# A change to a kernel

A Trainium2 kernel in Tile. Each change is traced through the code before it is run; then its result is given, and at the end why.

## The inputs

From the reference program:

~~~python
D_MODEL = 1024
BATCH = 1
SEQ = 512
DEPTH = 1
PLE_DIM = 256
CHUNK = 128
A_GROUPS = 8
A_GROUP_DIM = D_MODEL // A_GROUPS
A_WIDTH = A_GROUPS * A_GROUP_DIM
B_HEADS = 8
B_QK_DIM = 64
B_V_DIM = 2 * B_QK_DIM
B_QK_WIDTH = B_HEADS * 2 * B_QK_DIM
B_WIDTH = B_HEADS * B_V_DIM
Q_BLOCK = 128
ROPE_THETA = 10000.0
LN_EPS = 1e-5
RMS_EPS = 1e-5
DEEPNORM_ALPHA = (2 * DEPTH) ** 0.25
DEEPNORM_BETA = (8 * DEPTH) ** -0.25
IN_SIZES = (A_WIDTH, A_WIDTH, A_WIDTH, B_QK_WIDTH, B_QK_WIDTH, B_WIDTH, B_WIDTH, D_MODEL, D_MODEL)
IN_WIDTH = sum(IN_SIZES)
IN_OFFSETS = tuple(int(o) for o in np.cumsum(IN_SIZES)[:-1])
B_V_OFFSET = 3 * A_WIDTH + 2 * B_QK_WIDTH
kernel_name = "hybrid_gmlp_diffattn_gated_deepnorm"
_drawn_inputs = setup_inputs
def setup_inputs(seed: int = 0) -> dict:
    key = jax.random.key(seed)
    ks = jax.random.split(key, 24)
    f32 = jnp.float32
    nrm = lambda k, shape, scale: jax.random.normal(k, shape, f32) * scale
    x = nrm(ks[0], (BATCH, SEQ, D_MODEL), 1.0)
    p = nrm(ks[1], (DEPTH, BATCH, SEQ, PLE_DIM), 1.0)
    offset = jax.random.randint(ks[2], (BATCH, 1), 0, 1024, dtype=jnp.int32)
    positions = offset + jnp.arange(SEQ, dtype=jnp.int32)[None, :]
    w_in = nrm(ks[3], (DEPTH, D_MODEL, IN_WIDTH), D_MODEL ** -0.5)
    w_in = w_in.at[:, :, B_V_OFFSET:B_V_OFFSET + B_WIDTH].multiply(DEEPNORM_BETA)
    a_ln_g = 1.0 + nrm(ks[4], (DEPTH, A_WIDTH), 0.05)
    a_ln_b = nrm(ks[5], (DEPTH, A_WIDTH), 0.02)
    a_w_s = nrm(ks[6], (DEPTH, A_GROUPS, CHUNK, CHUNK), CHUNK ** -0.5)
    a_b_s = 1.0 + nrm(ks[7], (DEPTH, A_GROUPS, CHUNK), 0.1)
    b_lam_q1 = nrm(ks[8], (DEPTH, B_QK_DIM), 0.1)
    b_lam_k1 = nrm(ks[9], (DEPTH, B_QK_DIM), 0.1)
    b_lam_q2 = nrm(ks[10], (DEPTH, B_QK_DIM), 0.1)
    b_lam_k2 = nrm(ks[11], (DEPTH, B_QK_DIM), 0.1)
    b_subln_g = 1.0 + nrm(ks[12], (DEPTH, B_V_DIM), 0.05)
    w_branch_a = nrm(ks[13], (DEPTH, A_WIDTH, D_MODEL), A_WIDTH ** -0.5 * DEEPNORM_BETA)
    w_branch_b = nrm(ks[14], (DEPTH, B_WIDTH, D_MODEL), B_WIDTH ** -0.5 * DEEPNORM_BETA)
    w_out = nrm(ks[15], (DEPTH, D_MODEL, D_MODEL), D_MODEL ** -0.5 * DEEPNORM_BETA)
    w_ple = nrm(ks[16], (DEPTH, PLE_DIM, D_MODEL), PLE_DIM ** -0.5 * DEEPNORM_BETA)
    w_ple_gate = nrm(ks[17], (DEPTH, D_MODEL, D_MODEL), D_MODEL ** -0.5)
    ln_g = 1.0 + nrm(ks[18], (DEPTH, D_MODEL), 0.05)
    ln_b = nrm(ks[19], (DEPTH, D_MODEL), 0.02)
    return {"x": x, "p": p, "positions": positions, "w_in": w_in,
            "a_ln_g": a_ln_g, "a_ln_b": a_ln_b, "a_w_s": a_w_s, "a_b_s": a_b_s,
            "b_lam_q1": b_lam_q1, "b_lam_k1": b_lam_k1, "b_lam_q2": b_lam_q2, "b_lam_k2": b_lam_k2,
            "b_subln_g": b_subln_g, "w_branch_a": w_branch_a, "w_branch_b": w_branch_b,
            "w_out": w_out, "w_ple": w_ple, "w_ple_gate": w_ple_gate,
            "ln_g": ln_g, "ln_b": ln_b}
def setup_inputs(seed=0):
    import zlib
    import numpy as np
    out = dict(_drawn_inputs(seed))
    spreads = {}
    factors = {'a_ln_g': 36.242,
     'a_ln_b': 64.0,
     'a_b_s': 8.0,
     'b_lam_q1': 7.441,
     'b_lam_k1': 24.402,
     'b_lam_q2': 38.399,
     'b_lam_k2': 12.436,
     'b_subln_g': 21.502,
     'ln_b': 2.847}
    for name, (base, spread) in spreads.items():
        noise = np.random.default_rng([zlib.crc32(name.encode()), seed]).standard_normal(out[name].shape)
        drawn = base * np.exp(spread * noise) if base else spread * noise
        out[name] = __import__('jax').numpy.asarray(drawn.astype(out[name].dtype))
    for name, factor in factors.items():
        out[name] = (out[name] * factor).astype(out[name].dtype)
    return out
~~~

## The kernel

This version passes the check below.

~~~python
import heapq
import math
from contextlib import ExitStack
import numpy as np
import concourse.bass as bass
import concourse.tile as tile
from concourse import mybir
from concourse._compat import with_exitstack
from concourse.masks import make_identity
F32 = mybir.dt.float32
F32R = mybir.dt.float32r
BF16 = mybir.dt.bfloat16
I32 = mybir.dt.int32
AF = mybir.ActivationFunctionType
OP = mybir.AluOpType
AX = mybir.AxisListType
P = 128
D = 1024
T = 512
KT = D // P
NT = T // P
NH = 8
DK = 64
HALF = DK // 2
PLE = 256
ALPHA = 2.0 ** 0.25
LAM_INIT = 0.2
EPS = 1e-5
BIG = 1e30
WARM = 9
GATE = 6
ASK = 14
EARLY_ASK = ("k", "q", "zb")
HIGH = (2,)
LOW = (12,)
ROPE = (2, 6, 8, 14, 18)
STACK = (14, 4)
SWAP = 172
BEGIN = 14
STRETCH = 1.0
PERIOD = (13, 16, 20, 23)
COMBINE = (10, 10, 13, 11)
TURN = (23, 24, 32, 27)
VALUES = (34, 36, 41, 41)
TAIL = (2, 14, 26, 44)
NORM = (4, 50, 148, 172)
SPLITS = {"wb": ((4, 7), (13, 16)), "": ((1, 4), (8, 12))}
BEHIND = (8, 14)
GELU = 22
SILU = (20,)
SPATIAL = (222, 22)
MAKE = (2, 26, 146, 170, 290, 314, 440, 490)
TABLES = (30, 44)
TURN_K = (8, 11, 14, 17, 20, 26, 30)
TURN_Q = (36, 40, 44, 48, 54, 60, 64)
LAMBDAS = (130, 250, 334, 344)
FIRST_GATE = 168
SUMS_OF_X = (60, 66, 76, 82, 112, 118, 98, 104)
SUMS_OF_Y = (90, 120, 150, 180, 250, 268, 286, 304)
XS = (2, 8, 30, 13)
EARLY = 1
HELD = 3
CUT_YB = (2, 6)
CUT_YA = (4, 6)
GATES_B = (14, 40, 62, 126)
RESIDUE = (30, 18)
def two_pi_parts():
    rest, parts = 2.0 * math.pi, []
    for bits in (5, 1, 7, 7):
        e = math.floor(math.log2(rest)) - bits + 1
        q = math.floor(rest / 2.0 ** e) * 2.0 ** e
        parts.append(q)
        rest -= q
    parts.append(float(np.float32(rest)))
    return parts
def feature_units(off, n):
    return [("f", [off + g * P + c for c in range(P)]) for g in range(n)]
def rope_units(off, pair):
    out = []
    for a in range(2):
        first = off + 2 * pair * P + a * HALF
        out.append(("f", [first + u * DK + r for r in range(HALF) for u in range(4)]))
    return out
def token_units(off):
    return [("t", off + c * T, kk) for c in range(2) for kk in range(4)]
UA, VA, ZA, QO, KO, VO, ZB, GA, GB = (i * D for i in range(9))
QUARTERS = {"11": (0, 1), "21": (2, 3), "12": (4, 5), "22": (6, 7)}
CHAINS = (("a", "11"), ("c", "21"), ("a", "12"), ("b", "22"), ("a", "22"), ("b", "12"), ("a", "21"))
READY = ("11", "21", 0, "22", 1, 2, 3)
MAKING = ((0, "begin", "11"), (2, "begin", "22"), (0, "add", "12"), (2, "add", "12"),
          (1, "begin", 0), (1, "add", "22"), (3, "begin", 1), (3, "add", "21"))
def plan():
    units, steps, made_of = [], [], {}
    def add(name, w, us):
        for u in us:
            steps.append((name, len(units), "", None))
            units.append((w, u))
    def quad(name, w, us):
        first, last = len(units), {}
        units.extend((w, u) for u in us)
        for chain, quarter in CHAINS:
            for j in range(2):
                steps.append((name, first + QUARTERS[quarter][j], chain, last.get((chain, j))))
                last[chain, j] = len(steps) - 1
    def ready_quad(name, w, us):
        first = len(units)
        units.extend((w, u) for u in us)
        for what in READY:
            for j in range(2):
                unit = ("sum", what, j) if isinstance(what, int) else first + QUARTERS[what][j]
                steps.append((name, unit, "xy"[j], None))
        for q, us in QUARTERS.items():
            made_of[q] = [first + u for u in us]
    cols = [c for _, u in rope_units(KO, 0) + rope_units(QO, 0) for c in u]
    add("kq", "in", [("c", cols, kk) for kk in range(4)])
    add("zb", "in", feature_units(ZB, 2))
    add("ua", "in", feature_units(UA, EARLY))
    quad("v", "in", token_units(VO))
    for p in range(1, 4):
        add("k", "in", rope_units(KO, p))
        add("q", "in", rope_units(QO, p))
        add("zb", "in", feature_units(ZB + 2 * p * P, 2))
    add("ua", "in", feature_units(UA + EARLY * P, KT - EARLY))
    add("za", "in", feature_units(ZA, 8))
    quad("va", "in", token_units(VA))
    quad("ga", "in", token_units(GA))
    quad("gb", "in", token_units(GB))
    quad("pg", "pg", token_units(0))
    add("ple", "ple", [("p", 1), ("p", 0)])
    ready_quad("wb", "b", token_units(0))
    add("wa", "a", token_units(0))
    add("out", "out", token_units(0))
    return units, steps, made_of
UNITS, STEPS, MADE_OF = plan()
FOLLOWS = {step[3]: i for i, step in enumerate(STEPS) if step[3] is not None}
def pack(ws):
    out = np.empty((len(UNITS), P, 1024), np.float32)
    for i, (w, u) in enumerate(UNITS):
        a = ws[w]
        if u[0] == "f":
            cols = u[1]
            if cols[-1] - cols[0] == P - 1:
                s = a[:, cols[0]:cols[0] + P]
            else:
                s = a[:, cols]
            out[i] = s.reshape(KT, P, P).transpose(1, 0, 2).reshape(P, 1024)
        elif u[0] in "tc":
            _, c, kk = u
            s = a[2 * kk * P:(2 * kk + 2) * P]
            s = s[:, c:c + T] if u[0] == "t" else s[:, c]
            out[i] = s.reshape(2, P, T).transpose(1, 0, 2).reshape(P, 1024)
        else:
            s = a[:, u[1] * T:(u[1] + 1) * T]
            out[i] = s.reshape(2, P, T).transpose(1, 0, 2).reshape(P, 1024)
    return out
def bcast(ap, n, parts=P):
    return bass.AP(tensor=ap.tensor, offset=ap.offset, ap=[[0, parts], [1, n]])
@with_exitstack
def hybrid_layer(ctx: ExitStack, tc: tile.TileContext, a, out: bass.AP):
    nc = tc.nc
    pe, dve, act, pool, sp = nc.tensor, nc.vector, nc.scalar, nc.gpsimd, nc.sync
    ctx.enter_context(tc.manual_schedule())
    consts = ctx.enter_context(tc.tile_pool(name="consts", bufs=1))
    wraw = ctx.enter_context(tc.tile_pool(name="wraw", bufs=3))
    wsp = ctx.enter_context(tc.tile_pool(name="wsp", bufs=4))
    big = ctx.enter_context(tc.tile_pool(name="big", bufs=1))
    psum = ctx.enter_context(tc.tile_pool(name="psum", bufs=1, space=bass.MemoryType.PSUM))
    dram = ctx.enter_context(tc.tile_pool(name="dram", bufs=1, space=bass.MemoryType.DRAM))
    def pbank(tag, bufs):
        return psum.tile([P, T], F32, tag=tag, name=f"ps_{tag}", bufs=bufs)
    def pp():
        return pbank("pp", 3)
    def main_banks():
        return [pp(), pp(), pp(), pbank("tx", 1)]
    def other_banks():
        return [pbank("sc", 2), pbank("sc", 2), pbank("tr", 1), pbank("po", 1)]
    clock = [0, 0]
    agenda = []
    def later(n, fn, *args):
        clock[1] += 1
        heapq.heappush(agenda, (clock[0] + n, clock[1], fn, args))
    def product(ps, s, m, start, stop, read_within=False):
        pe.matmul(ps, s, m, start=start, stop=stop, skip_group_check=read_within)
        clock[0] += 1
        while agenda and agenda[0][0] <= clock[0]:
            _, _, fn, args = heapq.heappop(agenda)
            fn(*args)
    def flush(within=1 << 30):
        while agenda and agenda[0][0] <= clock[0] + within:
            _, _, fn, args = heapq.heappop(agenda)
            fn(*args)
    def three(ps, s_h, s_l, m_h, m_l, first, last, read_within=False):
        product(ps, s_h, m_h, first, False, read_within)
        product(ps, s_h, m_l, False, False, read_within)
        product(ps, s_l, m_h, False, last, read_within)
    W = a["w"]
    raw, split = {}, {}
    cursor = [0]
    def cut(h, l, x, alone=False):
        if alone:
            dve.tensor_copy(h, x)
        else:
            act.activation(h, x, AF.Copy)
        dve.tensor_tensor(out=l, in0=x, in1=h.bitcast(F32), op=OP.subtract)
    sums = []
    wsd = dram.tile([4, 2, P, 1024], F32, name="wsd")
    def weights(unit):
        return W[unit] if isinstance(unit, int) else wsd[unit[1], unit[2]]
    def make_sums(at):
        def step(n, what, of, j):
            source = weights(("sum", of, j) if isinstance(of, int) else MADE_OF[of][j])
            if what == "add":
                pool.dma_start(out=wsd[n, j], in_=source, accum_op=OP.add, max_dma_last_dim=4096)
            else:
                sp.dma_start(out=wsd[n, j], in_=source)
        for i, (n, what, of) in enumerate(MAKING):
            for j in range(2):
                later(at[i] + 12 * j, step, n, what, of, j)
    def load(u, pieces=1, first=sp):
        if u >= len(STEPS) or u in raw or STEPS[u][3] is not None:
            return
        _, unit, chain, _ = STEPS[u]
        if chain == "a" or chain == "x":
            if not sums:
                return
            r = sums[0]()
        else:
            r = wraw.tile([P, 1024], F32, name="wr", tag="wr")
        n = 1024 // pieces
        raw[u] = r
        for j in range(pieces):
            queue = sp if j else first
            queue.dma_start(out=r[:, j * n:(j + 1) * n], in_=weights(unit)[:, j * n:(j + 1) * n])
            yield
    def follow(u):
        if u in FOLLOWS:
            raw[FOLLOWS[u]] = raw[u]
            pool.dma_start(out=raw[u], in_=W[STEPS[FOLLOWS[u]][1]], accum_op=OP.add)
    def parts_of(u):
        h = wsp.tile([P, 1024], F32R, name="wh", tag="wh")
        l = wsp.tile([P, 1024], F32R, name="wl", tag="wl")
        split[u] = (h, l)
        return h, l
    def prep(u, pieces=1):
        if u < len(STEPS) and u not in split:
            run(load(u))
            h, l = parts_of(u)
            n = 1024 // pieces
            for j in range(pieces):
                s = slice(j * n, (j + 1) * n)
                cut(h[:, s], l[:, s], raw[u][:, s])
                yield
            follow(u)
    def spread(u, high=HIGH[0], low=LOW[0]):
        if u >= len(STEPS) or u in split:
            return
        h, l = parts_of(u)
        def high_part():
            act.activation(h, raw[u], AF.Copy)
        def low_part():
            dve.tensor_tensor(out=l, in0=raw[u], in1=h.bitcast(F32), op=OP.subtract)
            follow(u)
        later(high, high_part)
        later(low, low_part)
    def next_unit(name):
        u = cursor[0]
        assert STEPS[u][0] == name, (STEPS[u][0], name)
        cursor[0] += 1
        for g in (prep(u), prep(u + 1), prep(u + 2), load(u + 3), load(u + 4), load(u + 5)):
            run(g)
        spread(u + 3)
        if name in EARLY_ASK:
            later(ASK, lambda: run(load(u + 6)))
        return split.pop(u)
    def next_pair(name, i):
        u = cursor[0]
        assert STEPS[u][0] == name, (STEPS[u][0], name)
        cursor[0] += 2
        for j in range(4):
            assert u + j in raw, (u, j)
        run(prep(u))
        run(prep(u + 1))
        def ask(at, v, fits=lambda chain: True):
            if v < len(STEPS) and fits(STEPS[v][2]):
                later(at, lambda: run(load(v)))
        for v in range(u + 4, u + 8):
            ask(1, v, lambda chain: chain in ("x", "y"))
        within = [bool(v < len(STEPS) and STEPS[v][2]) for v in range(u, u + 6)]
        ask(1 if within[2] else 20, u + 6)
        ask(9, u + 5, lambda chain: chain != "b" and chain != "c")
        ask(12, u + 7, lambda chain: chain != "a" and (chain or within[4]))
        for j, at in enumerate(SPLITS.get(name, SPLITS[""])):
            spread(u + 2 + j, *(BEHIND if i == 5 and j and name != "wb" else at))
        return split.pop(u), split.pop(u + 1)
    def run(gen):
        for _ in gen:
            pass
    def feature_group(ps, name, mh, ml):
        h, l = next_unit(name)
        for k in range(KT):
            s = slice(k * P, (k + 1) * P)
            three(ps, h[:, s], l[:, s], mh[:, k, :], ml[:, k, :], k == 0, k == KT - 1)
    def token_chunk(banks, name, sh, sl):
        for k in range(KT):
            if k % 2 == 0:
                h, l = next_unit(name)
            m = slice((k % 2) * T, (k % 2 + 1) * T)
            for t in range(NT):
                ts = slice(t * P, (t + 1) * P)
                three(banks[t], sh[:, k, ts], sl[:, k, ts], h[:, m], l[:, m], k == 0, k == KT - 1)
    zeros = big.tile([P, T], BF16, name="zeros", tag="Y")
    dve.memset(zeros, 0.0)
    idle = pbank("po", 1)
    for _ in range(WARM):
        pe.matmul(idle, zeros[:, :P], zeros, start=True, stop=True)
    xh = big.tile([P, KT, T], F32R, name="xh", tag="X0")
    xl = big.tile([P, KT, T], F32R, name="xl", tag="X1")
    xr = big.tile([P, KT, T], F32, name="xr", tag="U")
    arrive = [load(u, 2, sp if u else act) for u in range(3)]
    next(arrive[0])
    for k in range(KT):
        sp.dma_start(out=xr[:, k, :], in_=a["xT"][k * P:(k + 1) * P, :])
        if k < 5:
            next(arrive[(k + 1) // 2])
    ident = consts.tile([P, P], F32, name="ident")
    make_identity(nc, ident)
    mask = consts.tile([P, T], F32, name="mask")
    pool.memset(mask, 0.0)
    pool.affine_select(out=mask[:, T - P:], in_=mask[:, T - P:], compare_op=OP.is_ge, fill=-BIG,
                       base=0, pattern=[[-1, P]], channel_multiplier=1)
    mhalf = consts.tile([P, 8], F32, name="mhalf")
    pool.memset(mhalf, -0.5)
    halfpi = consts.tile([P, 1], F32, name="halfpi")
    pool.memset(halfpi, math.pi / 2)
    cs = consts.tile([P, T], F32, name="cs")
    sn = consts.tile([P, T], F32, name="sn")
    invf = consts.tile([P, 1], F32, name="invf")
    g08 = consts.tile([P, 1], F32, name="g08")
    lamv = consts.tile([P, 4, DK], F32, name="lamv")
    def load_constants():
        sp.dma_start(out=g08, in_=a["subln_g"].rearrange("a p -> p a"))
        for i, n in enumerate(("q1", "k1", "q2", "k2")):
            sp.dma_start(out=lamv[:, i, :], in_=bcast(a["lam_" + n], DK))
    attn = ExitStack()
    ap_ = attn.enter_context(tc.tile_pool(name="attn", bufs=1))
    v = ap_.tile([P, NT, D], F32, name="v")
    def small(shape, name, bufs=6):
        return consts.tile(shape, F32, name=name, tag=name, bufs=bufs)
    def rope_tables():
        pos = ap_.tile([P, P], I32, name="pos", tag="m", bufs=6)
        ang = ap_.tile([P, P], F32, name="ang", tag="m", bufs=6)
        n = ap_.tile([P, P], F32, name="nn", tag="m", bufs=6)
        made = [ap_.tile([P, P], F32, name="made", tag="m", bufs=6) for _ in range(2)]
        spread_out = dram.tile([2, P, P], F32, name="tables")
        magic = 1.5 * 2.0 ** 23
        near = float(np.float32(2 * math.pi))
        def ask_positions():
            pool.dma_start(out=invf, in_=a["invf"])
            for c in range(NT):
                pool.dma_start(out=pos[c * HALF:(c + 1) * HALF, :],
                             in_=bcast(a["pos"][:, c * P:(c + 1) * P], P, HALF))
        def angles():
            dve.tensor_copy(ang, pos)
            dve.tensor_scalar(out=ang, in0=ang, scalar1=invf[:, 0:1], scalar2=None, op0=OP.mult)
        def reduce(parts):
            dve.tensor_scalar(out=n, in0=ang, scalar1=1.0 / (2 * math.pi), scalar2=magic,
                              op0=OP.mult, op1=OP.add)
            dve.tensor_scalar(out=n, in0=n, scalar1=magic, scalar2=None, op0=OP.subtract)
            for c in parts:
                dve.scalar_tensor_tensor(out=ang, in0=n, scalar=-c, in1=ang, op0=OP.mult, op1=OP.add)
        def sines():
            pi32 = float(np.float32(math.pi))
            dve.tensor_scalar(out=ang, in0=ang, scalar1=pi32, scalar2=-pi32, op0=OP.min, op1=OP.max)
            dve.scalar_tensor_tensor(out=n, in0=ang, scalar=-1.0, in1=ang, op0=OP.mult, op1=OP.max)
            act.activation(made[0], ang, AF.Sin)
            act.activation(made[1], n, AF.Sin, bias=halfpi[:, 0:1], scale=-1.0)
        def put():
            for i, t in enumerate(made):
                act.dma_start(out=spread_out[i], in_=t)
        def get():
            for i, (queue, t) in enumerate(((sp, sn), (pool, cs))):
                for u in range(4):
                    queue.dma_start(out=t[u:P:4, :].rearrange("f (c j) -> f c j", c=NT),
                                   in_=spread_out[i].rearrange("(c f) j -> f c j", c=NT))
        ask_positions()
        yield
        angles()
        reduce(two_pi_parts())
        yield
        reduce((near, float(np.float32(2 * math.pi - near))))
        sines()
        later(TABLES[0], put)
        later(TABLES[1], get)
        yield
    tables = rope_tables()
    next(tables)
    cuts = [prep(u, 2) for u in range(3)]
    for k in range(KT):
        cut(xh[:, k, :], xl[:, k, :], xr[:, k, :], k == 0)
        if k < 6:
            next(cuts[k // 2])
        if k in (4, 5):
            next(tables)
    neglam = consts.tile([P, 1], F32, name="neglam")
    lamd = consts.tile([P, 2], F32, name="lamd")
    lame = consts.tile([P, 2], F32, name="lame")
    def lam_dots():
        junk = small([P, DK], "junk", 1)
        for i in range(2):
            dve.tensor_tensor(out=junk, in0=lamv[:, 2 * i, :], in1=lamv[:, 2 * i + 1, :], op=OP.mult)
            dve.tensor_reduce(out=lamd[:, i:i + 1], in_=junk, axis=AX.X, op=OP.add)
        dve.tensor_scalar(out=g08, in0=g08, scalar1=1.0 - LAM_INIT, scalar2=None, op0=OP.mult)
    def lam_exps():
        act.activation(lame, lamd, AF.Exp)
    def lam():
        dve.tensor_tensor(out=neglam, in0=lame[:, 1:2], in1=lame[:, 0:1], op=OP.subtract)
        dve.tensor_scalar(out=neglam, in0=neglam, scalar1=-LAM_INIT, scalar2=None, op0=OP.add)
    tmp = []
    def pairs(turn):
        one, two = [pp(), pp()], [pp(), pbank("tx", 1)]
        return (one, two)[not turn], (one, two)[turn], [pbank("sc", 2) for _ in range(2)]
    def of_parts(h, l, k0, t0):
        def at(t, k):
            ts = slice(t0 + t * P, t0 + (t + 1) * P)
            return h[:, k0 + k, ts], l[:, k0 + k, ts]
        return at
    def of_sum(parts, c):
        def at(t, k):
            ts = slice(t * P, (t + 1) * P)
            return parts[0][:, c, k, ts], parts[1][:, c, k, ts]
        return at
    def operands(h, l, parts):
        s1, s2, n4, s3 = parts if callable(parts[0]) else [of_sum(parts, c) for c in range(4)]
        return (of_parts(h, l, 0, 0), of_parts(h, l, 4, 0), s1, n4, s2, s3, of_parts(h, l, 4, 2 * P))
    def quad(name, left, banks, place, done, last=None):
        X, Y, Z = banks
        kept = {}
        def keep(key, bank):
            kept[key] = tmp[0](key[0])
            act.activation(kept[key], bank, AF.Copy)
        def block(c, t, first, second, op, spare):
            z = place(c, t)
            z = spare if z is None else z
            dve.tensor_tensor(out=z, in0=first, in1=second, op=op)
            later(2, done, c, t, z, z)
        def after1(t):
            keep(("s1", t), Y[t])
        def after2(t):
            s1 = kept.pop(("s1", t))
            block(0, t, X[t], s1, OP.add, s1)
        def after5(t):
            keep(("s5", t), Z[t])
        def after6(t):
            keep(("s2", t), Y[t])
            later(2, block_of_6, t)
        def block_of_6(t):
            s2 = kept.pop(("s2", t))
            block(1, t, Z[t], s2, OP.subtract, s2)
        def after7(t):
            s5 = kept.pop(("s5", t))
            block(1, 2 + t, s5, Y[t], OP.subtract, s5)
        def after4(t):
            z = place(0, 2 + t)
            done(0, 2 + t, tmp[0]("z") if z is None else z, Y[t])
        steps = ((Y, True, after1), (X, True, after2), (Z, True, after5), (Z, False, None),
                 (Y, False, after6), (Y, False, after7), (Y, False, after4))
        for i, (bank, first, after) in enumerate(steps):
            w = next_pair(name, i)
            if i == 6 and last:
                last()
            for t in range(2):
                for k in range(4):
                    h, l = w[k // 2]
                    m = slice((k % 2) * T, (k % 2 + 1) * T)
                    three(bank[t], *left[i](t, k), h[:, m], l[:, m], first and k == 0, k == 3, True)
                if after:
                    later(1, after, t)
    ysd = dram.tile([2, 8, P, T], F32, name="ysd")
    def sums_of(source, store_to, tile_of, at, steps):
        made = {}
        def quarter(k, t):
            return source[:, k:k + 2, t * 2 * P:(t + 1) * 2 * P]
        def piece(kp, j):
            x11, x12 = quarter(2 * kp, 0), quarter(4 + 2 * kp, 0)
            x21, x22 = quarter(2 * kp, 1), quarter(4 + 2 * kp, 1)
            op, x, y = ((OP.subtract, x21, x22), (OP.subtract, made.get(0), x11),
                        (OP.add, made.get(1), x12), (OP.subtract, x11, x21))[j]
            m, h, l = (tile_of(i, j, kp) for i in range(3))
            made[j] = m
            dve.tensor_tensor(out=m, in0=x, in1=y, op=op)
            def store(i, part):
                act.dma_start(out=store_to[i, 2 * j + kp],
                              in_=part.rearrange("p a b -> p (a b)").bitcast(F32))
            def high():
                act.activation(h, m, AF.Copy)
                store(0, h)
            def low():
                dve.tensor_tensor(out=l, in0=m, in1=h.bitcast(F32), op=OP.subtract)
                later(5, store, 1, l)
            later(steps[0], high)
            later(steps[1], low)
        for i, n in enumerate(at):
            later(n, piece, i // 4, i % 4)
    stacks = {}
    def rope(name, p, banks=None, at=None, stack=STACK):
        A, B = banks or (pp(), pp())
        m, parts = [], []
        def turn(bank, table):
            m.append(ap_.tile([P, T], F32, name="m", tag="m", bufs=6))
            dve.tensor_tensor(out=m[-1], in0=bank, in1=table, op=OP.mult)
        def join():
            pool.tensor_tensor(out=m[0], in0=m[0], in1=m[3], op=OP.subtract)
            pool.tensor_tensor(out=m[2], in0=m[2], in1=m[1], op=OP.add)
        def high():
            parts.append(ap_.tile([P, 4, T], F32R, name="hl", tag="hl"))
            for j in range(2):
                act.activation(parts[0][:, j, :], m[2 * j], AF.Copy)
        def low():
            hl = parts[0]
            for j in range(2):
                pool.tensor_tensor(out=hl[:, 3 - j, :], in0=m[2 * j], in1=hl[:, j, :].bitcast(F32),
                                   op=OP.subtract)
            for hd in range(2):
                later(stack[0] + stack[1] * hd, get, hd)
        def get(hd):
            h = 2 * p + hd
            for n in ("k", "kx") if name == "k" and p else (name,):
                s = ap_.tile([P, 2, T], F32R, name=n, tag=n, bufs=3)
                stacks[n, h] = s
                for i in range(2):
                    rows = parts[0][2 * hd + i:P:4]
                    if n == "kx":
                        rows = rows[:, ::-1]
                    sp.dma_start(out=s[:, i, :].bitcast(F32), in_=rows.bitcast(F32))
            if name == "k" and p == 0:
                later(SWAP + 6 * hd, change_over, h)
        def change_over(h):
            s = ap_.tile([P, 2, T], F32R, name="kx", tag="kx", bufs=3)
            stacks["kx", h] = s
            for b in range(4):
                sp.dma_start(out=s[b:P:4].bitcast(F32), in_=stacks["k", h][3 - b:P:4].bitcast(F32))
        at = at or ROPE[:2] + ROPE
        for i, bank in enumerate((A, B)):
            if not banks:
                feature_group(bank, name, xh, xl)
            later(at[2 * i], turn, bank, cs)
            later(at[2 * i + 1], turn, bank, sn)
        for n, fn in zip(at[4:], (join, high, low)):
            later(n, fn)
    def gate_b(p, banks, at):
        for bank in banks:
            feature_group(bank, "zb", xh, xl)
        def out_of():
            for i, bank in enumerate(banks):
                act.activation(yb[0][:, 2 * p + i, :], bank, AF.Silu)
        later(at, out_of)
    def attention(p, begin, stretch=1.0):
        todo = {}
        def scores(h, i):
            n = (i + 1) * P
            q, k0, k1 = stacks["q", h], stacks["k", h], stacks["kx", h]
            sc = [pbank("sc", 2) for _ in range(2)]
            for m in range(2):
                for o, kk in enumerate((k0, k1)):
                    pe.matmul(sc[m][:, :n], q[:, m, i * P:(i + 1) * P], kk[:, m, :n],
                              start=o == 0, stop=o == 1)
            pr = [ap_.tile([P, T], F32, name=f"p{m}", tag=f"p{m}", bufs=3) for m in range(2)]
            if i == 0:
                todo["st", h] = small([P, NT, 4], "sth", 2)
            st = todo["st", h][:, i, :]
            for m in range(2):
                dve.tensor_tensor_reduce(out=pr[m][:, :n], in0=sc[m][:, :n], in1=mask[:, T - n:],
                                         scale=-(DK ** -0.5), scalar=3e38, op0=OP.add, op1=OP.min,
                                         accum_out=st[:, m:m + 1])
                if m == 0:
                    dve.tensor_scalar(out=st[:, 0:1], in0=st[:, 0:1], scalar1=-math.log(T),
                                      scalar2=None, op0=OP.add)
                act.activation(pr[m][:, :n], pr[m][:, :n], AF.Exp, bias=st[:, m:m + 1], scale=-1.0,
                               accum_out=st[:, 2 + m:3 + m])
            todo[h, i] = pr, st
        def combine(h, i):
            n = (i + 1) * P
            pr, st = todo[h, i]
            r1 = small([P, 1], "r1")
            dve.reciprocal(out=r1, in_=st[:, 3:4])
            rho = small([P, 1], "rho")
            dve.tensor_scalar(out=rho, in0=r1, scalar1=st[:, 2:3], scalar2=neglam[:, 0:1],
                              op0=OP.mult, op1=OP.mult)
            dve.scalar_tensor_tensor(out=pr[0][:, :n], in0=pr[1][:, :n], scalar=rho[:, 0:1],
                                     in1=pr[0][:, :n], op0=OP.mult, op1=OP.add)
            todo[h, i] = pr[0]
        def transposes(h, i):
            n = (i + 1) * P
            ad = todo[h, i]
            tr = pbank("tr", 1)
            for j in range(i + 1):
                pe.transpose(tr[:, j * P:(j + 1) * P], ad[:, j * P:(j + 1) * P], ident)
            at = ap_.tile([P, T], F32, name="at", tag="at", bufs=2)
            act.activation(at[:, :n], tr[:, :n], AF.Copy)
            todo[h, i] = at
        def values(h, i):
            at = todo.pop((h, i))
            if i == 0:
                todo["po", h] = pbank("po", 1)
            po = todo["po", h]
            for j in range(i + 1):
                pe.matmul(po[:, i * P:(i + 1) * P], at[:, j * P:(j + 1) * P],
                          v[:, j, h * P:(h + 1) * P], start=j == 0, stop=j == i)
        def squares(h):
            po = todo.pop(("po", h))
            r0 = small([P, NT], "r0h", 2)
            dve.reciprocal(out=r0, in_=todo.pop(("st", h))[:, :, 2])
            on = ap_.tile([P, NT, P], F32, name="on", tag="on")
            dve.tensor_tensor(out=on, in0=po.rearrange("p (i d) -> p i d", i=NT),
                              in1=r0[:, :, None].to_broadcast([P, NT, P]), op=OP.mult)
            dve.tensor_scalar(out=on, in0=on, scalar1=2.0 ** 64, scalar2=-2.0 ** 64, op0=OP.min, op1=OP.max)
            sq = ap_.tile([P, NT, P], F32, name="sq", tag="at", bufs=2)
            act.activation(sq, on, AF.Square, scale=2.0 ** -8)
            todo["sq", h] = on, sq
        def norm(h):
            on, sq = todo["sq", h]
            ss = small([P, NT], "ss", 2)
            f = small([P, NT], "f", 2)
            ok = small([P, NT], "ok", 2)
            dve.tensor_reduce(out=ss, in_=sq, axis=AX.X, op=OP.add)
            dve.tensor_scalar(out=ok, in0=ss, scalar1=2.0 ** 112, scalar2=None, op0=OP.is_lt)
            dve.tensor_scalar(out=ss, in0=ss, scalar1=2.0 ** 112, scalar2=2.0 ** 16 / P,
                              op0=OP.min, op1=OP.mult)
            dve.tensor_scalar(out=ss, in0=ss, scalar1=EPS, scalar2=None, op0=OP.add)
            pool.tensor_tensor(out=f, in0=ss, in1=mhalf[:, :NT], op=OP.pow)
            pool.tensor_tensor(out=f, in0=f, in1=ok, op=OP.mult)
            todo["f", h] = f
        def scale(h):
            on, _ = todo["sq", h]
            f = todo.pop(("f", h))
            pool.tensor_tensor(out=on, in0=on, in1=f[:, :, None].to_broadcast([P, NT, P]), op=OP.mult)
        def turned(h):
            on, _ = todo.pop(("sq", h))
            tr = pbank("tx" if h < NH - 1 else "tr", 1)
            for i in range(NT):
                pe.transpose(tr[:, i * P:(i + 1) * P], on[:, i, :], ident)
            z = yb[0][:, h, :]
            dve.scalar_tensor_tensor(out=z, in0=tr, scalar=g08[:, 0:1], in1=z, op0=OP.mult, op1=OP.mult)
        at = begin
        for hd in range(2):
            h = 2 * p + hd
            for i in range(NT):
                n = round(at)
                later(n, scores, h, i)
                later(n + COMBINE[i], combine, h, i)
                later(n + TURN[i], transposes, h, i)
                later(n + VALUES[i], values, h, i)
                at += PERIOD[i] * stretch
            n += VALUES[NT - 1]
            for d, fn in zip(TAIL, (squares, norm, scale, turned)):
                later(n + d, fn, h)
    later(LAMBDAS[0], load_constants)
    for n, fn in zip(LAMBDAS[1:], (lam_dots, lam_exps, lam)):
        later(n, fn)
    xsy = big.tile([P, 2, 2, 4, 2 * P], F32R, name="xsy", tag="Y")
    pieces = {}
    def sums_of_x(at, steps):
        raws = {}
        def quarter(k, t):
            return xr[:, k:k + 2, t * 2 * P:(t + 1) * 2 * P]
        def place(j, kp, part):
            if j % 2 == 0:
                return xsy[:, j // 2, part, 2 * kp:2 * kp + 2, :]
            i = 4 * (j // 2) + 2 * kp + part
            tag, bufs = (("p0", 3), ("p1", 3), ("at", 2))[i // 3]
            pieces[j, kp, part] = ap_.tile([P, 2, 2 * P], F32R, name="piece", tag=tag, bufs=bufs)
            return pieces[j, kp, part]
        def piece(j, kp):
            if kp == 0 and j < 2:
                raws[j] = ap_.tile([P, 2, 2, 2 * P], F32, name="raw", tag="kq"[j], bufs=3)
            x11, x12 = quarter(2 * kp, 0), quarter(4 + 2 * kp, 0)
            x21, x22 = quarter(2 * kp, 1), quarter(4 + 2 * kp, 1)
            m, other = (raws[i][:, kp] if i in raws else None for i in ((0, 1), (1, 0), (1, 0), (0, 1))[j])
            op, x, y = ((OP.subtract, x21, x22), (OP.subtract, other, x11),
                        (OP.add, m, x12), (OP.subtract, x11, x21))[j]
            dve.tensor_tensor(out=m, in0=x, in1=y, op=op)
            h, l = place(j, kp, 0), place(j, kp, 1)
            def high():
                act.activation(h, m, AF.Copy)
            def low():
                dve.tensor_tensor(out=l, in0=m, in1=h.bitcast(F32), op=OP.subtract)
            later(steps[0], high)
            later(steps[1], low)
        for i, n in enumerate(at):
            later(n, piece, i // 2, i % 2)
    def of_piece(j):
        def at(t, k):
            ts = slice(t * P, (t + 1) * P)
            if j % 2 == 0:
                return tuple(xsy[:, j // 2, part, k, ts] for part in range(2))
            return tuple(pieces[j, k // 2, part][:, k % 2, ts] for part in range(2))
        return at
    sums[:] = [lambda: ap_.tile([P, 1024], F32, name="wa", tag="kx", bufs=3)]
    sums_of_x(SUMS_OF_X, (4, 9))
    first_kq = main_banks()
    for k in range(KT):
        if k % 2 == 0:
            h, l = next_unit("kq")
        for i, bank in enumerate(first_kq):
            s = slice((k % 2) * T + i * P, (k % 2) * T + (i + 1) * P)
            three(bank, h[:, s], l[:, s], xh[:, k, :], xl[:, k, :], k == 0, k == KT - 1)
    rope("k", 0, first_kq[:2], TURN_K)
    rope("q", 0, first_kq[2:], TURN_Q)
    gate_b(0, (pbank("tr", 1), pbank("po", 1)), FIRST_GATE)
    ua = big.tile([P, KT, T], F32, name="ua", tag="U")
    def ua_out(g, bank):
        act.activation(ua[:, g, :], bank, AF.Copy)
    def ua_groups(groups):
        for g in groups:
            bank = pp()
            feature_group(bank, "ua", xh, xl)
            later(2, ua_out, g, bank)
    ua_groups(range(EARLY))
    def load_first_sums(name):
        u = min(u for u in range(len(STEPS)) if STEPS[u][0] == name)
        for j in range(2):
            run(load(u + j))
    yb = []
    def place_yb():
        yb.append(big.tile([P, NH, T], F32, name="yb", tag="Y"))
    def place_v(c, t):
        return v[:, t, c * T:(c + 1) * T]
    def v_done(c, t, z, source):
        if source is not z:
            act.activation(z, source, AF.Copy)
    tmp.append(lambda name: ap_.tile([P, T], F32, name=name, tag="m", bufs=6))
    later(FIRST_GATE - 24 * EARLY - 1, place_yb)
    quad("v", operands(xh, xl, [of_piece(j) for j in range(4)]),
         ([pp(), pp()], [pbank("sc", 2) for _ in range(2)], [pp(), pbank("tx", 1)]), place_v, v_done)
    sums.clear()
    make_sums(MAKE)
    for p in range(1, 4):
        attention(p - 1, BEGIN)
        rope("k", p)
        rope("q", p)
        gate_b(p, (pp(), pp()), GATE)
    attention(3, BEGIN, STRETCH)
    parts_of_y = []
    def of_rope(i, j, kp):
        if kp:
            return post.tile([P, 2, 2 * P], F32R if i else F32, name=f"s{i}", tag="t", bufs=6)
        if i == 0:
            return ap_.tile([P, 2, 2 * P], F32, name="sm", tag="m", bufs=6)
        if not parts_of_y:
            parts_of_y.append(ap_.tile([P, 4, 2, 2 * P], F32R, name="hl", tag="hl"))
        return parts_of_y[0][:, j % 2 * 2 + i - 1]
    sums_of(yb[0], ysd, of_rope, SUMS_OF_Y, (10, 18))
    ua_groups(range(EARLY, KT))
    def ua_gelu(g):
        act.activation(ua[:, g, :], ua[:, g, :], AF.Gelu)
    def za_groups(groups, tile_of):
        def gate_a(g, bank):
            sz = tile_of()
            def silu(source):
                act.activation(sz, source, AF.Silu)
                later(4, times)
            def times():
                dve.tensor_tensor(out=ua[:, g, :], in0=ua[:, g, :], in1=sz, op=OP.mult)
            if g < len(SILU):
                act.activation(sz, bank, AF.Copy)
                later(SILU[g], silu, sz)
            else:
                silu(bank)
        for g in groups:
            bank = pp()
            feature_group(bank, "za", xh, xl)
            later(2, gate_a, g, bank)
    for g in range(KT):
        later(GELU + 2 * g, ua_gelu, g)
    za_groups(range(HELD), lambda: ap_.tile([P, T], F32, name="sz", tag="m", bufs=6))
    flush(8)
    attn.close()
    post = ctx.enter_context(tc.tile_pool(name="post", bufs=1))
    sums[:] = [lambda: post.tile([P, 1024], F32, name="wa", tag="wa", bufs=3)]
    tmp[0] = lambda name: post.tile([P, T], F32, name=name, tag="t", bufs=6)
    def sum_tiles():
        return [post.tile([P, 4, 4, 2 * P], F32R, name=n, tag=tag) for n, tag in (("xsh", "P0"), ("xsl", "P1"))]
    xs = sum_tiles()
    of_x = operands(xh, xl, xs)
    load_first_sums("va")
    def load_sum(parts, source, c):
        for i, part in enumerate(parts):
            sp.dma_start(out=part[:, c].rearrange("p (e a) t -> p e (a t)", e=2).bitcast(F32),
                         in_=source[i, 2 * c:2 * c + 2].rearrange("e p t -> p e t"))
    def sums_again(at, steps):
        x = {}
        def ask(kp):
            if kp:
                two = post.tile([P, 2, 2, T], F32, name="xt", tag="R")
                x[kp] = two[:, 0], two[:, 1]
            else:
                x[kp] = [post.tile([P, 2, T], F32, name="xt", tag=tag) for tag in "gb"]
            for i in range(2):
                k = 4 * i + 2 * kp
                sp.dma_start(out=x[kp][i], in_=a["xT"][k * P:(k + 2) * P, :].rearrange("(k p) t -> p k t", p=P))
        def piece(kp, j):
            x11, x12, x21, x22 = (x[kp][i][:, :, t * 2 * P:(t + 1) * 2 * P] for t in range(2) for i in range(2))
            c, m, op, first, second = ((0, x22, OP.subtract, x21, x22), (3, x21, OP.subtract, x11, x21),
                                       (1, x11, OP.subtract, x22, x11), (2, x12, OP.add, x11, x12))[j]
            h, l = (part[:, c, 2 * kp:2 * kp + 2, :] for part in xs)
            dve.tensor_tensor(out=m, in0=first, in1=second, op=op)
            later(steps[0], lambda: act.activation(h, m, AF.Copy))
            later(steps[1], lambda: dve.tensor_tensor(out=l, in0=m, in1=h.bitcast(F32), op=OP.subtract))
        for kp in range(2):
            later(at[0] + at[1] * kp, ask, kp)
            for j in range(4):
                later(at[2] + at[3] * (4 * kp + j), piece, kp, j)
    sums_again(XS, (5, 10))
    va = post.tile([P, NT, D], F32, name="va", tag="V")
    ga_t = post.tile([P, D], F32, name="ga_t", tag="g")
    ba_t = post.tile([P, D], F32, name="ba_t", tag="b")
    aux = post.tile([P, 2, 8, P], F32, name="aux", tag="R")
    wsT, bst = aux[:, 0], aux[:, 1]
    def mask_ws():
        pool.affine_select(out=wsT, in_=wsT, compare_op=OP.is_ge, fill=0.0, base=0,
                           pattern=[[0, 8], [1, P]], channel_multiplier=-1)
    later(190, sp.dma_start, wsT, a["wsT"])
    later(215, sp.dma_start, ga_t, bcast(a["a_ln_g"], D))
    later(240, sp.dma_start, ba_t, bcast(a["a_ln_b"], D))
    later(265, sp.dma_start, bst.rearrange("p g t -> p (g t)"), bcast(a["a_b_s"], D))
    later(290, mask_ws)
    za_groups(range(HELD, KT), lambda: tmp[0]("sz"))
    def rstd_of(st):
        mv = small([P, 2], "mv")
        dve.bn_aggr(out=mv, in_=st)
        dve.tensor_scalar(out=mv[:, 1:2], in0=mv[:, 1:2], scalar1=EPS, scalar2=None, op0=OP.add)
        rs = small([P, 1], "rs")
        pool.tensor_tensor(out=rs, in0=mv[:, 1:2], in1=mhalf[:, 0:1], op=OP.pow)
        return mv, rs
    def va_done(c, t, z, source):
        act.activation(z, source, AF.Gelu)
    def va_norm(t):
        st = small([P, 2, 6], "vst", 4)
        z = va[:, t, :]
        for c in range(2):
            dve.bn_stats(out=st[:, c, :], in_=va[:, t, c * T:(c + 1) * T])
        mv, rs = rstd_of(st)
        def centre():
            dve.scalar_tensor_tensor(out=z, in0=z, scalar=mv[:, 0:1], in1=ga_t,
                                     op0=OP.subtract, op1=OP.mult)
        def shift():
            dve.scalar_tensor_tensor(out=z, in0=z, scalar=rs[:, 0:1], in1=ba_t,
                                     op0=OP.mult, op1=OP.add)
        later(8, centre)
        later(16, shift)
    def spatial(g):
        sa = pbank("tr" if g % 2 else "po", 1)
        for t in range(NT):
            pe.matmul(sa[:, t * P:(t + 1) * P], va[:, t, g * P:(g + 1) * P], wsT[:, g, :],
                      start=True, stop=True)
        def gated():
            y = ua[:, g, :]
            y2 = tmp[0]("y")
            dve.tensor_tensor(out=y2.rearrange("p (n t) -> p n t", n=NT),
                              in0=sa.rearrange("p (n t) -> p n t", n=NT),
                              in1=bst[:, None, g, :].to_broadcast([P, NT, P]), op=OP.add)
            dve.tensor_tensor(out=y, in0=y, in1=y2, op=OP.mult)
        later(4, gated)
    quad("va", of_x, pairs(True), lambda c, t: va[:, t, c * T:(c + 1) * T], va_done)
    for t in range(NT):
        later(NORM[t], va_norm, t)
    for g in range(KT):
        later(SPATIAL[0] + SPATIAL[1] * g, spatial, g)
    gates = {n: dram.tile([NT, 2, P, T], F32, name=f"gate_{n}") for n in ("ga", "gb")}
    def gate_done(name):
        def done(c, t, z, source):
            act.activation(z, source, AF.Sigmoid)
            sp.dma_start(out=gates[name][t, c], in_=z)
        return done
    quad("ga", of_x, pairs(False), lambda c, t: None, gate_done("ga"))
    quad("gb", of_x, pairs(True), lambda c, t: None, gate_done("gb"))
    phl = []
    def load_p():
        phl.append(post.tile([P, 2, 2, T], F32R, name="phl", tag="R"))
        for k in range(2):
            pt = tmp[0]("pt")
            sp.dma_start(out=pt, in_=a["pT"][k * P:(k + 1) * P, :])
            later(40 + 12 * k, cut, phl[0][:, 0, k, :], phl[0][:, 1, k, :], pt)
    later(64, load_p)
    base = post.tile([P, NT, D], F32, name="base", tag="V")
    def embedding_gate(c, t, z, source):
        act.activation(z, source, AF.Sigmoid)
    quad("pg", of_x, pairs(False), lambda c, t: base[:, t, c * T:(c + 1) * T], embedding_gate)
    gate = {}
    def load_gate(name, c, t):
        gate[name, c, t] = tmp[0]("gate")
        sp.dma_start(out=gate[name, c, t], in_=gates[name][t, c])
    def embed(c, t, bank):
        z = base[:, t, c * T:(c + 1) * T]
        dve.tensor_tensor(out=z, in0=bank, in1=z, op=OP.mult)
    def residue(c, t):
        z = base[:, t, c * T:(c + 1) * T]
        x = tmp[0]("x")
        sp.dma_start(out=x, in_=a["x"][t * P:(t + 1) * P, c * T:(c + 1) * T])
        later(20, lambda: dve.scalar_tensor_tensor(out=z, in0=x, scalar=ALPHA, in1=z,
                                                   op0=OP.mult, op1=OP.add))
    ybh = big.tile([P, KT, T], F32R, name="ybh", tag="X0")
    ybl = big.tile([P, KT, T], F32R, name="ybl", tag="X1")
    ys = sum_tiles()
    def cut_yb(g, half):
        ts = slice(half * 2 * P, (half + 1) * 2 * P)
        cut(ybh[:, g, ts], ybl[:, g, ts], yb[0][:, g, ts])
    tx = pbank("tx", 1)
    banks = other_banks(), [tx, pp(), pp(), pp()]
    for i, (g, half) in enumerate([(g, 0) for g in range(KT)] + [(g, 1) for g in range(4, KT)]):
        later(CUT_YB[0] + CUT_YB[1] * i, cut_yb, g, half)
    for i, c in enumerate((0, 2, 1, 3)):
        later(4 + 22 * i, load_sum, ys, ysd, c)
    for c in (1, 0):
        h, l = next_unit("ple")
        for t in range(NT):
            ts = slice(t * P, (t + 1) * P)
            for k in range(2):
                m = slice(k * T, (k + 1) * T)
                three(banks[c][t], phl[0][:, 0, k, ts], phl[0][:, 1, k, ts], h[:, m], l[:, m], k == 0, k == 1)
            later(1, embed, c, t, banks[c][t])
    ya = []
    def cut_ya(g):
        cut(ya[0][:, g, :], ya[1][:, g, :], ua[:, g, :])
    def begin_ya():
        ya.extend(post.tile([P, KT, T], F32R, name=n, tag=tag) for n, tag in (("yah", "P0"), ("yal", "P1")))
        for g in range(KT):
            later(CUT_YA[0] + CUT_YA[1] * g, cut_ya, g)
    mb = []
    def place_b(c, t):
        if not mb:
            mb.append(big.tile([P, NT, D], F32, name="mb", tag="Y"))
        return mb[0][:, t, c * T:(c + 1) * T]
    def mb_done(c, t, z, source):
        dve.tensor_tensor(out=z, in0=source, in1=gate.pop(("gb", c, t)), op=OP.mult)
    def load_gates_b(c, t, tag):
        two = post.tile([P, 2, T], F32, name="two", tag=tag)
        gate["gb", c, t], gate["gb", c, t + 1] = two[:, 0, :], two[:, 1, :]
        sp.dma_start(out=two, in_=gates["gb"][t:t + 2, c].rearrange("t p n -> p t n"))
    for i, (c, t) in enumerate(((0, 0), (1, 0), (1, 2), (0, 2))):
        later(GATES_B[i], load_gates_b, c, t, "gb"[i % 2])
    quad("wb", operands(ybh, ybl, ys), pairs(True), place_b, mb_done, begin_ya)
    for i in range(8):
        later(RESIDUE[0] + RESIDUE[1] * i, residue, i % 2, i // 2)
    lg = post.tile([P, D], F32, name="lg", tag="g")
    lb = post.tile([P, D], F32, name="lb", tag="b")
    later(100, sp.dma_start, lg, bcast(a["ln_g"], D))
    later(130, sp.dma_start, lb, bcast(a["ln_b"], D))
    mh = big.tile([P, KT, T], F32R, name="mh", tag="X0")
    ml = big.tile([P, KT, T], F32R, name="ml", tag="X1")
    def merge(c, t, bank):
        m = gate.pop(("ga", c, t))
        dve.tensor_tensor(out=m, in0=bank, in1=m, op=OP.mult)
        dve.tensor_tensor(out=m, in0=m, in1=mb[0][:, t, c * T:(c + 1) * T], op=OP.add)
        later(12, merge_turn, c, t, m)
    def merge_turn(c, t, m):
        bank = pp() if c else pbank("sc", 2)
        for j in range(4):
            pe.transpose(bank[:, j * P:(j + 1) * P], m[:, j * P:(j + 1) * P], ident)
        at = slice(4 * c, 4 * c + 4), slice(t * P, (t + 1) * P)
        turned = bank.rearrange("p (j t) -> p j t", j=4)
        act.activation(mh[:, at[0], at[1]], turned, AF.Copy)
        dve.tensor_tensor(out=ml[:, at[0], at[1]], in0=turned, in1=mh[:, at[0], at[1]].bitcast(F32),
                          op=OP.subtract)
    for c in range(2):
        banks = main_banks() if c else other_banks()
        for t in range(NT):
            later(64 + 6 * t, load_gate, "ga", c, t)
        token_chunk(banks, "wa", ya[0], ya[1])
        for t in range(NT):
            later(2 + 6 * t, merge, c, t, banks[t])
    zst = [small([P, 2 if t < NT - 1 else 3, 6], "vst", 4) for t in range(NT)]
    def residual(t, piece, n, bank):
        z = base[:, t, piece * n:(piece + 1) * n]
        dve.tensor_tensor(out=z, in0=bank, in1=z, op=OP.add)
        dve.bn_stats(out=zst[t][:, piece if n == T else piece - 1, :], in_=z)
    def last_norm(t, cuts):
        mv, rs = rstd_of(zst[t])
        for c in cuts:
            z = base[:, t, c]
            dve.scalar_tensor_tensor(out=z, in0=z, scalar=mv[:, 0:1], in1=lg[:, c],
                                     op0=OP.subtract, op1=OP.mult)
        for c in cuts:
            z = base[:, t, c]
            dve.scalar_tensor_tensor(out=z, in0=z, scalar=rs[:, 0:1], in1=lb[:, c], op0=OP.mult, op1=OP.add)
            sp.dma_start(out=out[t * P:(t + 1) * P, c], in_=z)
    banks = other_banks()
    token_chunk(banks, "out", mh, ml)
    for t in range(NT):
        later(2 + 6 * t, residual, t, 0, T, banks[t])
    units = []
    for t in range(NT):
        ts = slice(t * P, (t + 1) * P)
        n = T if t < NT - 1 else T // 2
        for j in range(T // n):
            bank = pp()
            for k in range(KT):
                if len(units) <= k // 2:
                    units.append(next_unit("out"))
                h, l = units[k // 2]
                m = slice((k % 2) * T + j * n, (k % 2) * T + (j + 1) * n)
                three(bank[:, :n], mh[:, k, ts], ml[:, k, ts], h[:, m], l[:, m], k == 0, k == KT - 1)
            later(1, residual, t, T // n + j, n, bank[:, :n])
        later(1, last_norm, t, [slice(0, D)] if t < NT - 1 else [slice(0, T), slice(T, D)])
    flush()
def kernel(**inputs):
    import concourse.bacc as _bacc
    from concourse.bass_utils import run_bass_kernel_spmd as _run
    i = {k: np.asarray(v) for k, v in inputs.items()}
    inv_freq = np.power(10000.0, -np.arange(0, DK, 2) / DK).astype(np.float32)
    host = {
        "w": pack({"in": i["w_in"][0], "a": i["w_branch_a"][0], "b": i["w_branch_b"][0],
                   "out": i["w_out"][0], "ple": i["w_ple"][0], "pg": i["w_ple_gate"][0]}),
        "x": i["x"][0],
        "xT": i["x"][0].T,
        "pT": i["p"][0, 0].T,
        "pos": i["positions"],
        "invf": np.tile(inv_freq, 4)[:, None],
        "a_ln_g": i["a_ln_g"],
        "a_ln_b": i["a_ln_b"],
        "wsT": i["a_w_s"][0].transpose(2, 0, 1),
        "a_b_s": i["a_b_s"][0].reshape(1, D),
        "lam_q1": i["b_lam_q1"],
        "lam_k1": i["b_lam_k1"],
        "lam_q2": i["b_lam_q2"],
        "lam_k2": i["b_lam_k2"],
        "subln_g": i["b_subln_g"],
        "ln_g": i["ln_g"],
        "ln_b": i["ln_b"],
    }
    nc = _bacc.Bacc("TRN2", target_bir_lowering=False, num_devices=1)
    arrays, args = {}, {}
    for name, v in host.items():
        arr = np.ascontiguousarray(v)
        arrays[f"in_{name}"] = arr
        args[name] = nc.dram_tensor(f"in_{name}", arr.shape, mybir.dt.from_np(arr.dtype),
                                    kind="ExternalInput").ap()
    out = nc.dram_tensor("out_0", (T, D), F32, kind="ExternalOutput").ap()
    with tile.TileContext(nc) as tc:
        hybrid_layer(tc, args, out)
    r = _run(nc, [arrays], core_ids=[0])
    return r.results[0]["out_0"].reshape(1, T, D)
~~~

## The check

Each version is built for the chip and then run in the instruction-level simulator with its race detector on. The run must end, and the outputs must be finite and agree with the reference within bounds. A version can fail by a data race, a semaphore race, a deadlock, NaN or inf, wrong values, a read of memory that it has not written, or a refusal by the build. The simulator fills memory that was never written with NaN and refuses most reads of bytes that still belong to an earlier tile. Tile gives a tile its slot at its first write; tiles of one tag take their slots in the order in which the code first writes them, while other ready work may be reordered; a deadlock over slots is found when the kernel is built.

## Change 1, to the kernel above

~~~diff
--- before.py
+++ after.py
@@ -51,13 +51,13 @@
 SPATIAL = (222, 22)
 MAKE = (2, 26, 146, 170, 290, 314, 440, 490)
 TABLES = (30, 44)
-TURN_K = (8, 11, 14, 17, 20, 26, 30)
-TURN_Q = (36, 40, 44, 48, 54, 60, 64)
+TURN_K = (3, 6, 9, 12, 16, 24, 28)
+TURN_Q = (18, 21, 30, 33, 38, 62, 66)
 LAMBDAS = (130, 250, 334, 344)
 FIRST_GATE = 168
-SUMS_OF_X = (60, 66, 76, 82, 112, 118, 98, 104)
+SUMS_OF_X = (60, 66, 132, 140, 160, 168, 184, 192)
 SUMS_OF_Y = (90, 120, 150, 180, 250, 268, 286, 304)
-XS = (2, 8, 30, 13)
+XS = (2, 8, 22, 14)
 EARLY = 1
 HELD = 3
 CUT_YB = (2, 6)
~~~

### Trace

1. The diff, hunk by hunk. All four lines are delays counted in `product` calls.
- `TURN_K`: `turn`, `join`, `high`, `low` of `rope("k", 0)` move earlier; banks `first_kq[:2]`, tags "m", "hl", "k", "kx".
- `TURN_Q`: the `turn`s and `join` move earlier, `high` and `low` later; banks `first_kq[2:]`, tags "m", "hl", "q".
- `SUMS_OF_X`: pieces 2 to 7 move later; `raws`, `xsy`, tags "p0", "p1", "at"; they read `xr` (tag "U").
- `XS`: pieces of `sums_again` start at 22 with step 14; tags "g", "b", "R", `xs`.

2. The clock. `sums_of_x` is called at clock 0. The kq loop issues 8 × 4 × 3 = 96 products, so both `rope` calls are scheduled at 96. `gate_b(0)` runs two groups of 24: clock 96 to 144. `ua = big.tile(..., tag="U")` is made at 144, the ua group runs 144 to 168, and `ua_out` writes `ua` at 170. `quad("v")` starts at 168; step i spans 168 + 24i to 192 + 24i. Check: `place_yb` at 168 + 168 − 24 − 1 = 311 precedes `out_of` at 144 + 168 = 312, which agrees with the constants.

3. `TURN_K`. Turns at 99, 102, 105, 108, all after the last kq product (96). `join` 112, `high` 120, `low` 124. `get` at 138 and 142, `change_over` at 310 and 320. The first k `scores` come at 336 + 14 = 350. That closes.

4. `TURN_Q`. Turns at 114, 117, 126, 129. Tag "m" has 6 slots: k holds four until `low` (124), q turns 1 and 2 take the other two, and turns 3 and 4 need the slots of k's `m[1]` and `m[3]`, last read by `join` at 112. Tag "hl" (1 slot): k's is last read by `get` at 142, and q's `high` writes at 158. The banks are read by 129, before `pp()` is rewritten from 145. q's `get` runs at 176 and 180 under tag "q", 3 slots, with `raws[1]` holding one: enough.

5. `SUMS_OF_X`. `piece(i // 2, i % 2)` now runs at: j=0 at 60, 66; j=1 at 132, 140; j=2 at 160, 168; j=3 at 184, 192. `high` follows by 4, `low` by 9.
Consumers: `left` = (x, x, s1, n4, s2, s3, x), with s1 = piece 0, n4 = piece 1, s2 = piece 2, s3 = piece 3. Step 2 starts at 216, step 3 at 240, step 4 at 264, step 5 at 288. The last lows are at 75, 149, 177, 201. Every piece is written ahead of its reader.

6. Order on `raws`. j=2 overwrites `raws[1]` in place at 160 and 168, after j=1's lows at 141 and 149. j=3 writes `raws[0]`, last read by j=1 at 140. Tag "k": `raws[0]` plus two k stacks fill 3 slots. No fault here.

7. Does `xr` outlive its slot? `big` has `bufs=1`, and `xr` and `ua` share tag "U". j=3 reads `x11` and `x21` from `xr` on DVE at 184 and 192; before the change the last read was at 118. `ua_out` is traced at 170: `act.activation(ua[:, g, :], bank, AF.Copy)` needs the slot that `xr` holds until piece (3, 1) has run. Tile hands the slot over only after all accessors of `xr`, so this ACT copy waits for a DVE instruction traced 22 products later.

8. Is that wait a cycle? The kernel runs under `tc.manual_schedule()`. The Trainium skill, "PSUM — Partial Sum Buffer", states that the ScalarE and VectorE queues are strict FIFO. With queues in traced order:
- ACT: `ua_out` at 170, then `high` of piece (2, 1) at 172, `act.activation(h, m, AF.Copy)`.
- DVE: `low` of piece (2, 1) at 177 reads `h`, then piece (3, 0) at 184 and (3, 1) at 192.
The chain: `ua_out` waits on the release of `xr`; the release waits on DVE 192; DVE 192 sits behind DVE 177; DVE 177 waits on ACT 172; ACT 172 sits behind `ua_out`. The cycle is closed.

9. Could reordering break it? If the scheduler postpones `ua_out`, pieces (3, 0) and (3, 1) need only `xr` and `raws[0]`, and `xr` would be released. Tag "pp": `first_kq` takes three, the ua bank reuses one, and X = `[pp(), pp()]` is first written at 193. `Z[0]` at 217 can take the ua bank, freed after `ua_out`. That would resolve, so the failure rests on the traced order being kept. The whole `later` agenda and the choice of 311 just ahead of 312 fit a kept order.

10. `XS`. `ask` at 2 and 10; pieces at 22 + 14i, the last at 120, its `low` at 130. `two` (tag "R") is released at 130, before `wsT` is written at 190; the "g" and "b" tiles are done by 74, before 215 and 240. `quad("va")` starts at 5 × 24 = 120 and step 2 at 168, after 130. Closed.

11. Weighing. The `rope` and `XS` moves close on their counts. The one fault is the reads of `xr` at 184 and 192, after the write of `ua` at 170 into the same single slot. Both tiles are tracked, so a race or a stale read ranks below the slot cycle of step 8, which the build would meet first. A pass needs the scheduler to leave the traced order. The forecast is a deadlock found at build.

Verdict before the run: it deadlocks (chance of passing: 17 in 100).

### Result

The version deadlocked.

~~~text
DeadlockException: Deadlock detected!
Tile ua_452 (needed by I-504, InstActivation from kernel.py::712) is waiting for a slot of tag 'U' of pool 'big' (bufs=1); all of that tag's slots are held by xr_89.
Tile wr_672 (needed by I-673, InstDMACopy from kernel.py::233) is waiting for a slot of tag 'wr' (without tag= or offset=, a tile's tag is its name) of pool 'wraw' (bufs=3); all of that tag's slots are held by wr_373, wr_501, wr_524.
If the tiles on a line above must be live at the same time, raise bufs= for their tag or give some of them another tag.
  line 1039, in kernel: with tile.TileContext(nc) as tc:
~~~

## Trying a fix

Steps 7 and 8 of the trace found this: `ua_452`, needed by I-504, waits for the one slot of tag 'U', held by `xr_89` for the pieces at 184 and 192. The `SUMS_OF_X` line set it off. Those two pieces must be traced before `ua_out` at 170.

~~~diff
--- before.py
+++ after.py
@@ -56,5 +56,5 @@
 LAMBDAS = (130, 250, 334, 344)
 FIRST_GATE = 168
-SUMS_OF_X = (60, 66, 132, 140, 160, 168, 184, 192)
+SUMS_OF_X = (60, 66, 132, 140, 160, 168, 148, 154)
 SUMS_OF_Y = (90, 120, 150, 180, 250, 268, 286, 304)
 XS = (2, 8, 22, 14)
~~~

The last reads of `xr` now come at 148, 154, 160 and 168, all traced before `ua_out` at 170, so its wait points only backwards. Pieces 3 overwrite `raws[0]` after its readers at 132 and 140; pieces 2 overwrite `raws[1]` after the lows at 141 and 149. Tags "k", "q", "p0", "p1" and "at" stay within their counts. The narrow gap of two products and a fault hidden in the moved `rope` or `XS` delays remain as risks, both small. Chance of passing: 90 in 100.

The patched version passed the check.

The run confirms that the build orders the patched version and that its outputs pass; it was not run on a chip. It neither tests `TURN_K`, `TURN_Q` or `XS` alone nor shows the links between the queues. The patch cures the deadlock and gives up part of the delay of the two j=3 pieces: at 148 and 154 they again precede j=2, yet stay 50 products later than the 98 and 104 of the first kernel. "must be traced before `ua_out` at 170" is too strong: a later first write of `ua` could also restore the order.

## Why change 1 failed

The rule fits the message: with `bufs=1`, the next tile of a tag gets the slot only once the earlier tile is released, after its last access. A wait for that release is harmless while that access is traced first. In the original kernel the last read of `xr` stood at 118, ahead of `ua_out`, which protected the same lines. The `wr` line is likely a consequence: stalled cuts never free those tiles.

On a chip. The build stops while the instructions are being ordered, so no program exists and nothing reaches a chip.

The trace in hindsight. The forecast of the trace was right.

Step 4: "k holds four until `low` (124)" is false; only `m[0]` and `m[2]` last until 124, while `m[1]` and `m[3]` end at `join`, 112.

Step 5: "n4 = piece 1, s2 = piece 2" is false; `s1, s2, n4, s3 = parts` gives s2 = piece 1, read from 264, and n4 = piece 2, read from 240. In the failing version both are still complete earlier, at 149 and 177. The patched version keeps those times.

Steps 8 and 9 rested on `tc.manual_schedule()`. The first result settles the doubt of step 9: reordering did not free `xr` for `ua_out`. The message does not name the links at 172 and 177, so that part of the cycle stays likely.

To carry over. When a change delays accesses of a tile, compare its last access with the first write of the tile that needs its slot, which with `bufs=1` is the next tile of the tag. If the access falls later, follow the queues of both instructions for a wait that closes a cycle.
